# # Rework of the closing stage: finer loads of the expert rows, interleaved sums on the tensor engine, the final layer norm on the vector engine but for the root, half-row stores

A Trainium2 kernel in raw Bass, reviewed for correctness before it was run.

## The reference

~~~python
import math
import jax, jax.numpy as jnp
from jax import lax
import numpy as np
D_MODEL = 1024
BATCH = 1
SEQ = 512
DEPTH = 1
D_RWKV = D_MODEL
RWKV_HEAD = 64
RWKV_HEADS = D_RWKV // RWKV_HEAD
LORA_W = 64
LORA_A = 64
LORA_G = 128
DECAY_SCALE = math.exp(-0.5)
GN_EPS = 64e-5
D_CONV = D_MODEL
CONV_WIDTH = 31
N_EXPERTS = 64
TOP_K = 8
N_GROUPS = 8
TOPK_GROUPS = 4
D_EXPERT = 256
D_SHARED = 256
ROUTED_SCALE = 2.5
MOE_BLOCK = 1024
N_BRANCH = 2
LN_EPS = 1e-5
RW_SPLITS = (D_RWKV, D_RWKV, D_RWKV, LORA_W, LORA_W, LORA_A, LORA_A, LORA_G)
RW_COLS = sum(RW_SPLITS)
P_TOTAL = RW_COLS + 2 * D_CONV + N_BRANCH * D_MODEL
kernel_name = "hybrid_rwkv7_conformer_moe_encoder"
def layer_norm(x, w=None, b=None, eps=LN_EPS):
    xf = x.astype(jnp.float32)
    mu = jnp.mean(xf, -1, keepdims=True)
    var = jnp.mean(jnp.square(xf - mu), -1, keepdims=True)
    y = (xf - mu) * lax.rsqrt(var + eps)
    if w is not None:
        y = y * w.astype(jnp.float32) + b.astype(jnp.float32)
    return y.astype(x.dtype)
def centred_shift(p, mu_prev, mu_next):
    p_prev = jnp.pad(p, ((0, 0), (1, 0), (0, 0)))[:, :-1]
    p_next = jnp.pad(p, ((0, 0), (0, 1), (0, 0)))[:, 1:]
    return p + mu_prev * (p_prev - p) + mu_next * (p_next - p)
def wkv7_scan(r, w, k, v, kk, a, reverse):
    B, S, H, N = r.shape
    xs = tuple(jnp.swapaxes(t, 0, 1) for t in (r, w, k, v, kk, a))
    def step(state, inp):
        r_t, w_t, k_t, v_t, kk_t, a_t = inp
        s_kk = jnp.einsum('bhvk,bhk->bhv', state, kk_t)
        new = (state * w_t[:, :, None, :]
               - s_kk[..., None] * (kk_t * a_t)[:, :, None, :]
               + v_t[..., None] * k_t[:, :, None, :])
        read = state if reverse else new
        return new, jnp.einsum('bhvk,bhk->bhv', read, r_t)
    _, ys = lax.scan(step, jnp.zeros((B, H, N, N), jnp.float32), xs, reverse=reverse)
    return jnp.swapaxes(ys, 0, 1)
def rwkv7_branch(p_rw, w0, w_up, a0, a_up, g_up, k_k, k_a, r_k, lnx_w, lnx_b):
    B, S, _ = p_rw.shape
    H, N = RWKV_HEADS, RWKV_HEAD
    f32 = jnp.float32
    idx = np.cumsum(RW_SPLITS)[:-1].tolist()
    r, k, v, wl_f, wl_b, al_f, al_b, gl = jnp.split(p_rw.astype(f32), idx, axis=-1)
    heads = lambda t: t.reshape(B, S, H, N)
    g = jax.nn.sigmoid(gl) @ g_up.astype(f32)
    kk = heads(k * k_k.astype(f32))
    kk = kk / jnp.maximum(jnp.linalg.norm(kk, axis=-1, keepdims=True), 1e-12)
    r_h, v_h = heads(r), heads(v)
    outs = []
    ks = []
    for d, (wl, al) in enumerate(((wl_f, al_f), (wl_b, al_b))):
        decay = jnp.exp(-DECAY_SCALE * jax.nn.sigmoid(w0[d].astype(f32) + jnp.tanh(wl) @ w_up[d].astype(f32)))
        a = jax.nn.sigmoid(a0[d].astype(f32) + al @ a_up[d].astype(f32))
        k_d = k * (1.0 + (a - 1.0) * k_a.astype(f32))
        ks.append(k_d)
        outs.append(wkv7_scan(r_h, heads(decay), heads(k_d), v_h, kk, heads(a), reverse=(d == 1)))
    y = outs[0] + outs[1]
    mu = jnp.mean(y, -1, keepdims=True)
    var = jnp.mean(jnp.square(y - mu), -1, keepdims=True)
    y = ((y - mu) * lax.rsqrt(var + GN_EPS)).reshape(B, S, D_RWKV) * lnx_w.astype(f32) + lnx_b.astype(f32)
    bonus = jnp.sum(r_h * heads(ks[0]) * r_k.astype(f32), -1, keepdims=True) * v_h
    return (y + bonus.reshape(B, S, D_RWKV)) * g
def conformer_conv_branch(p_conv, conv_w, conv_b, cnorm_w, cnorm_b, cpw_w, cpw_b):
    h_a, h_b = jnp.split(p_conv, 2, axis=-1)
    h = h_a * jax.nn.sigmoid(h_b)
    pad = CONV_WIDTH // 2
    h = lax.conv_general_dilated(h, conv_w[:, None, :].astype(h.dtype), window_strides=(1,),
                                 padding=[(pad, pad)], dimension_numbers=('NWC', 'WIO', 'NWC'),
                                 feature_group_count=D_CONV) + conv_b
    h = jax.nn.silu(layer_norm(h, cnorm_w, cnorm_b))
    return h @ cpw_w + cpw_b
def token_mix(u, w_in, shift_mu, w0, w_up, a0, a_up, g_up, k_k, k_a, r_k, lnx_w, lnx_b,
              conv_w, conv_b, cnorm_w, cnorm_b, cpw_w, cpw_b, gate_b, w_o):
    proj = u @ w_in
    p_rw, p_conv, p_gate = jnp.split(proj, [RW_COLS, RW_COLS + 2 * D_CONV], axis=-1)
    p_rw = centred_shift(p_rw, shift_mu[0], shift_mu[1])
    y_a = rwkv7_branch(p_rw, w0, w_up, a0, a_up, g_up, k_k, k_a, r_k, lnx_w, lnx_b).astype(u.dtype)
    y_b = conformer_conv_branch(p_conv, conv_w, conv_b, cnorm_w, cnorm_b, cpw_w, cpw_b)
    g_a, g_b = jnp.split(jax.nn.sigmoid(p_gate + gate_b.reshape(-1)), N_BRANCH, axis=-1)
    return (g_a * y_a + g_b * y_b) @ w_o
def moe_ffn(u, router_w, router_b, exp_gate, exp_up, exp_down, sh_gate, sh_up, sh_down):
    B, S, D = u.shape
    T = B * S
    f32 = jnp.float32
    ut = u.reshape(T, D)
    scores = jax.nn.sigmoid(ut.astype(f32) @ router_w.astype(f32))
    sel = scores + router_b.astype(f32)
    grp = sel.reshape(T, N_GROUPS, N_EXPERTS // N_GROUPS)
    grp_score = jnp.sum(lax.top_k(grp, 2)[0], -1)
    _, gidx = lax.top_k(grp_score, TOPK_GROUPS)
    rows = jnp.arange(T)[:, None]
    gmask = jnp.zeros((T, N_GROUPS), bool).at[rows, gidx].set(True)
    emask = jnp.repeat(gmask, N_EXPERTS // N_GROUPS, axis=1)
    _, eidx = lax.top_k(jnp.where(emask, sel, -jnp.inf), TOP_K)
    w_sel = jnp.take_along_axis(scores, eidx, axis=1)
    w_sel = w_sel / jnp.sum(w_sel, -1, keepdims=True) * ROUTED_SCALE
    gate = jnp.zeros((T, N_EXPERTS), f32).at[rows, eidx].set(w_sel)
    blk = math.gcd(T, MOE_BLOCK)
    def expert_block(args):
        ub, gb = args
        h = jax.nn.silu(jnp.einsum('td,edf->tef', ub, exp_gate)) * jnp.einsum('td,edf->tef', ub, exp_up)
        h = h * gb[..., None].astype(h.dtype)
        return jnp.einsum('tef,efd->td', h, exp_down)
    routed = lax.map(expert_block, (ut.reshape(T // blk, blk, D), gate.reshape(T // blk, blk, N_EXPERTS)))
    shared = (jax.nn.silu(ut @ sh_gate) * (ut @ sh_up)) @ sh_down
    return (routed.reshape(T, D).astype(u.dtype) + shared).reshape(B, S, D)
def setup_inputs(seed: int = 0) -> dict:
    key = jax.random.key(seed)
    ks = iter(jax.random.split(key, 48))
    L, D, E, F, Fs = DEPTH, D_MODEL, N_EXPERTS, D_EXPERT, D_SHARED
    beta = (8.0 * DEPTH) ** -0.25
    nrm = lambda shape, s: jax.random.normal(next(ks), shape, jnp.float32) * s
    uni = lambda shape, lo, hi: jax.random.uniform(next(ks), shape, jnp.float32, lo, hi)
    gain = lambda shape: 1.0 + nrm(shape, 0.05)
    return {
        "x": nrm((BATCH, SEQ, D), 1.0),
        "c": nrm((BATCH, D), 1.0),
        "ada_w": nrm((L, D, 6 * D), 0.5 * D ** -0.5),
        "ada_b": nrm((L, 6 * D), 0.02),
        "w_in": nrm((L, D, P_TOTAL), D ** -0.5),
        "shift_mu": uni((L, 2, RW_COLS), 0.0, 0.5),
        "w0": uni((L, 2, D_RWKV), -5.0, 1.0),
        "w_up": nrm((L, 2, LORA_W, D_RWKV), 0.1),
        "a0": nrm((L, 2, D_RWKV), 0.2),
        "a_up": nrm((L, 2, LORA_A, D_RWKV), 0.5 * LORA_A ** -0.5),
        "g_up": nrm((L, LORA_G, D_RWKV), LORA_G ** -0.5),
        "k_k": 0.85 + nrm((L, D_RWKV), 0.05),
        "k_a": gain((L, D_RWKV)),
        "r_k": nrm((L, RWKV_HEADS, RWKV_HEAD), 0.1),
        "lnx_w": gain((L, D_RWKV)),
        "lnx_b": nrm((L, D_RWKV), 0.02),
        "conv_w": nrm((L, CONV_WIDTH, D_CONV), CONV_WIDTH ** -0.5),
        "conv_b": nrm((L, D_CONV), 0.02),
        "cnorm_w": gain((L, D_CONV)),
        "cnorm_b": nrm((L, D_CONV), 0.02),
        "cpw_w": nrm((L, D_CONV, D), beta * D_CONV ** -0.5),
        "cpw_b": nrm((L, D), 0.02),
        "gate_b": nrm((L, N_BRANCH, D), 0.1),
        "w_o": nrm((L, D, D), beta * D ** -0.5),
        "ln1_w": gain((L, D)),
        "ln1_b": nrm((L, D), 0.02),
        "router_w": nrm((L, D, E), D ** -0.5),
        "router_b": nrm((L, E), 0.01),
        "exp_gate": nrm((L, E, D, F), D ** -0.5),
        "exp_up": nrm((L, E, D, F), D ** -0.5),
        "exp_down": nrm((L, E, F, D), beta * F ** -0.5),
        "sh_gate": nrm((L, D, Fs), D ** -0.5),
        "sh_up": nrm((L, D, Fs), D ** -0.5),
        "sh_down": nrm((L, Fs, D), beta * Fs ** -0.5),
        "ln2_w": gain((L, D)),
        "ln2_b": nrm((L, D), 0.02),
    }
def reference(x, c, ada_w, ada_b, w_in, shift_mu, w0, w_up, a0, a_up, g_up, k_k, k_a, r_k,
              lnx_w, lnx_b, conv_w, conv_b, cnorm_w, cnorm_b, cpw_w, cpw_b, gate_b, w_o,
              ln1_w, ln1_b, router_w, router_b, exp_gate, exp_up, exp_down,
              sh_gate, sh_up, sh_down, ln2_w, ln2_b):
    alpha = (2.0 * DEPTH) ** 0.25
    for l in range(DEPTH):
        mod = jax.nn.silu(c) @ ada_w[l] + ada_b[l]
        sh1, sc1, gt1, sh2, sc2, gt2 = jnp.split(mod[:, None, :], 6, axis=-1)
        u1 = layer_norm(x) * (1.0 + sc1) + sh1
        mix = token_mix(u1, w_in[l], shift_mu[l], w0[l], w_up[l], a0[l], a_up[l], g_up[l],
                        k_k[l], k_a[l], r_k[l], lnx_w[l], lnx_b[l], conv_w[l], conv_b[l],
                        cnorm_w[l], cnorm_b[l], cpw_w[l], cpw_b[l], gate_b[l], w_o[l])
        x = layer_norm(alpha * x + (1.0 + gt1) * mix, ln1_w[l], ln1_b[l])
        u2 = layer_norm(x) * (1.0 + sc2) + sh2
        ffn = moe_ffn(u2, router_w[l], router_b[l], exp_gate[l], exp_up[l], exp_down[l],
                      sh_gate[l], sh_up[l], sh_down[l])
        x = layer_norm(alpha * x + (1.0 + gt2) * ffn, ln2_w[l], ln2_b[l])
    return x
_drawn_inputs = setup_inputs
def setup_inputs(seed=0):
    import zlib
    import numpy as np
    out = dict(_drawn_inputs(seed))
    spreads = {}
    factors = {'lnx_b': 2.804, 'conv_b': 2.867, 'cnorm_b': 3.016, 'ln2_b': 2.943, 'cnorm_w': 2.823}
    for name, (base, spread) in spreads.items():
        noise = np.random.default_rng([zlib.crc32(name.encode()), seed]).standard_normal(out[name].shape)
        drawn = base * np.exp(spread * noise) if base else spread * noise
        out[name] = __import__('jax').numpy.asarray(drawn.astype(out[name].dtype))
    for name, factor in factors.items():
        out[name] = (out[name] * factor).astype(out[name].dtype)
    return out
~~~

## The kernel before

This version passed the check below.

Parts that the change does not touch are left out, as marked.

~~~python
from contextlib import ExitStack
import math
import concourse.bass as bass
from concourse import mybir
F32 = mybir.dt.float32
I32 = mybir.dt.int32
F32R = mybir.dt.float32r
ALU = mybir.AluOpType
ACT = mybir.ActivationFunctionType
AX_X = mybir.AxisListType.X
P = 128
T = 512
D = 1024
KC = D // P
TT = T // P
CW = 31
PAD = CW // 2
LN_EPS = 1e-5
RW_COLS = 3 * D + 4 * 64 + 128
MODS = 6
RW_TILES = RW_COLS // P
NPAR = 8
# ... lines 23 to 44 left out
class Scope:
# ... lines 46 to 51 left out
    def sb(self, name, shape, dt=F32):
        return self.ctx.enter_context(self.nc.sbuf_tensor(f"{self.stage}_{name}", list(shape), dt))
    def ps(self, name, shape=(P, 512)):
        return self.ctx.enter_context(self.nc.psum_tensor(f"{self.stage}_{name}", list(shape), F32))
    def sem(self, name):
        self.sems.append(self.nc.alloc_semaphore(f"{self.stage}_{name}"))
        return self.sems[-1]
HD = 64
C = 64
LEVELS = 6
MASKS = {"mlow": (LEVELS - 1, C // 2), "mup": (LEVELS - 1, C // 2), "mg": (2, 2, C), "side": (2,), "eye": (C,),
# ... lines 63 to 107 left out
N_COLS, N_PAR = 6, 7
def modulation_and_norm(nc, g, x, c, ada_w, ada_b, shift_mu, conv_w, conv_b, cnorm_w, cnorm_b, cpw_b, gate_b,
                        w0, a0, k_k, k_a, r_k, lnx_w, lnx_b, w_in):
    with ExitStack() as ctx:
        s = Scope(nc, ctx, "mod")
        GROUP = 512
        NG = 2 * D // GROUP
# ... lines 115 to 143 left out
        ROW_LOADS = 15
        BIAS_ROW = N_COLS * KC + 2 * RW_TILES
# ... lines 146 to 305 left out
RKV = ("r", "k", "v")
TILES = [(kind, i) for i in range(KC) for kind in ("hb", "ha")] \
# ... lines 308 to 310 left out
N_U = len(TILES)
TILES += [("cpw", n) for n in range(KC)]
RAW, SPLIT, BANKS_P, N_ST = 5, 4, 5, 4
MOD_AFTER = list(range(20, 44, 3))
# ... lines 315 to 334 left out
def projections_and_conv(nc, g, ada_w, ada_b, w_in, cpw_w, w_up, a_up):
    with ExitStack() as ctx:
        s = Scope(nc, ctx, "proj")
        N = len(TILES)
        quota, ends = tap_plan()
        E_CONV = ends[-1]
# ... lines 341 to 344 left out
        QRI, KB = [g["QRI0"], g["QRI1"]], [g["KB0"], g["KB1"]]
# ... lines 346 to 350 left out
        MG = 4 * D // KC
        MC = MG // P
# ... lines 353 to 371 left out
        S = {n: s.sem(n) for n in names}
# ... lines 373 to 467 left out
        def _(pe):
# ... lines 469 to 501 left out
            def variance():
                pe.wait_ge(S["cent"], KC)
                for k in range(KC):
                    pe.wait_ge(S["sq_done"], k + 1)
                    ins = nc.tensor.matmul(pstat[:], g["mean1024"][:], hsq[:, k], start=(k == 0), stop=(k == KC - 1))
                ins.then_inc(S["var_done"], 1)
            def norm_kk():
                pe.wait_ge(S["kk_sq"], 1)
# ... lines 510 to 544 left out
        def _(act):
# ... lines 546 to 550 left out
            def evict(n):
# ... lines 552 to 558 left out
                elif kind == "ga":
                    nc.scalar.activation(wait_stored(act, n), src, ACT.Sigmoid, bias=cols[:, 4, i:i + 1]).then_inc(out, 1)
                elif kind == "gb":
                    nc.scalar.activation(gb[:, i], src, ACT.Sigmoid, bias=cols[:, 5, i:i + 1]).then_inc(out, 1)
                elif kind in RKV or kind == "lora":
                    tile = TILE0[kind] + i
                    nc.scalar.activation(wait_stored(act, n), src, ACT.Copy, scale=mu[:, 2, tile:tile + 1]).then_inc(S["base_done"], 1)
            def read_part(c):
                act.wait_ge(S["mod_done"], c + 1)
                if c >= 2:
                    act.wait_ge(S["part_read"], c - 1)
                nc.scalar.activation(part[:, c % 2], pmod[:], ACT.Copy).then_inc(S["part_done"], 1)
            def squares():
                for k in range(KC):
                    act.wait_ge(S["cent"], k + 1)
                    nc.scalar.activation(hsq[:, k], hc[:, k], ACT.Square).then_inc(S["sq_done"], 1)
            def root():
                act.wait_ge(S["var_done"], 1)
                nc.scalar.activation(rs[:], pstat[:], ACT.Sqrt, bias=g["eps"][:, 0:1]).then_inc(S["std_done"], 1)
            def silu(ks):
                for k in ks:
# ... lines 580 to 588 left out
            def squares_kk():
                act.wait_ge(S["inb_in"], 48)
                act.wait_ge(S["mod_done"], KC)
                nc.scalar.activation(kk0, inb0[:, 1], ACT.Copy, scale=par[:, 0, 4:5]).then_inc(S["kk_done"], 1)
                nc.scalar.activation(sq2, inb0[:, 1], ACT.Square, scale=par[:, 0, 4:5]).then_inc(S["kk_sq"], 1)
            def root_kk():
                act.wait_ge(S["ss_done"], 1)
                act.wait_ge(S["var_done"], 1)
                nc.scalar.activation(nrm, pmod[:], ACT.Sqrt).then_inc(S["root_done"], 1)
            def tanh_parts(d):
                act.wait_ge(S["zw"], 2 * d + 2)
                nc.scalar.activation(tw[d], pmod[:], ACT.Tanh, scale=0.5, bias=par[:, 0, d:d + 1]).then_inc(S["th"], 1)
                nc.scalar.activation(ta[d], prow[:], ACT.Tanh, scale=0.5, bias=par[:, 0, 2 + d:3 + d]).then_inc(S["th"], 1)
            def exps(d):
                act.wait_ge(S["edone"], d + 1)
# ... lines 604 to 607 left out
                ch(nc.scalar.activation(tw[d], tw[d], ACT.Exp))
                nc.scalar.activation(Ls[d], Ls[d], ACT.Exp, scale=-1.0).then_inc(S["exps"], 1)
            for n in range(N):
                if n == N_U:
# ... lines 612 to 620 left out
                if n == 4 * KC:
                    act.wait_ge(S["lora_in"], 64)
                    nc.scalar.activation(lo[:, 2], lo[:, 2], ACT.Sigmoid).then_inc(S["lo_tanh"], 1)
                if n == E_CONV + 2:
                    squares_kk()
# ... lines 626 to 628 left out
                if n == E_CONV + 8:
                    nc.scalar.activation(lo[:, 0], lo[:, 0], ACT.Tanh).then_inc(S["lo_tanh"], 1)
                if n == E_CONV + 10:
                    tanh_parts(0)
# ... lines 633 to 643 left out
        def _(v):
# ... lines 645 to 651 left out
            def evict(n):
# ... lines 653 to 658 left out
                elif kind in RKV or kind == "lora":
                    tile = slice(TILE0[kind] + i, TILE0[kind] + i + 1)
                    to = st[:, slot_of[n][0]]
                    v.wait_ge(S["base_done"], len([m for m in range(n + 1) if TILES[m][0] in (*RKV, "lora")]))
                    ch(nc.vector.scalar_tensor_tensor(to[:, 1:T], src[:, 0:T - 1], mu[:, 0, tile], to[:, 1:T], ALU.mult, ALU.add))
                    nc.vector.scalar_tensor_tensor(to[:, 0:T - 1], src[:, 1:T], mu[:, 1, tile], to[:, 0:T - 1],
# ... lines 665 to 669 left out
            def taps(count):
                for _ in range(count):
# ... lines 672 to 680 left out
                    else:
                        ch.wait(0 if at == 2 * CW - 1 else 1)
                        ins = nc.vector.scalar_tensor_tensor(hc[:, k], src, cwT[:, k, j:j + 1], hc[:, k], ALU.mult, ALU.add)
                        if j < CW - 1:
# ... lines 685 to 687 left out
            def centre():
                v.wait_ge(S["mean_done"], 1)
                for k in range(KC):
                    nc.vector.tensor_tensor(hc[:, k], hc[:, k], pstat[:], ALU.subtract).then_inc(S["cent"], 1)
            def normal():
                v.wait_ge(S["rs_done"], 1)
# ... lines 694 to 700 left out
            def split_h():
                for k in range(KC):
                    v.wait_ge(S["h_high"], k + 1)
                    nc.vector.tensor_tensor(u_lo[:, k], hc[:, k], u_hi[:, k].bitcast(F32), ALU.subtract).then_inc(S["h_split"], 1)
            for k in range(4, KC):
                nc.vector.tensor_tensor(u_lo[:, k], g["u1T"][:, k], u_hi[:, k].bitcast(F32), ALU.subtract).then_inc(S["u_split"], 1)
            ch.mark(nc.vector.memset(hp[:, :, 0:PAD], 0.0))
            ch.mark(nc.vector.memset(hp[:, :, PAD + T:], 0.0))
            ch.wait()
            for n in range(2, SPLIT):
                low(n)
            for n in range(N + 1):
# ... lines 713 to 726 left out
                if n == E_CONV + 4:
                    v.wait_ge(S["std_done"], 1)
                    nc.vector.reciprocal(rs[:], rs[:]).then_inc(S["rs_done"], 1)
                if n == E_CONV + 5:
                    normal()
                if n == E_CONV + 6:
# ... lines 733 to 735 left out
                    for d in range(2):
                        ch.mark(nc.vector.tensor_copy(QRI[d][:, 2], g["eye"][:].unsqueeze(1).broadcast_to([P, NCH, C])))
                    ch.wait()
                if n == E_CONV + 11:
                    scan(0)
                if n == E_CONV + 13:
                    scan(1)
def constants(nc, g):
    with ExitStack() as ctx:
# ... lines 745 to 748 left out
        def _(pool):
            nc.gpsimd.memset(g["ident"][:], 0.0).then_inc(ms, 1)
            nc.gpsimd.memset(g["cz"][:], 0.0).then_inc(done, 1)
            nc.gpsimd.memset(g["sel"][:, 0:7], 0.0).then_inc(done, 1)
# ... lines 753 to 760 left out
NCH = T // C
PAIRS = D // P
JOBS = 2 * PAIRS
DS = math.exp(-0.5)
GN_EPS = 64e-5
HALF_C = C // 2
QUAD = NCH // 2
STEPS = LEVELS - 1
UNITS = 2
HEADS = [slice(h * HD, (h + 1) * HD) for h in range(2)]
FILL = {0: {"A1": (("T0", 0), ("AC", 0)), "B1": (("TQ", 0), ("SUMS", 0)), "A2": (("Z", 1), ("SS", 0)), "B2": (("Z", 2), ("TV", 0)),
# ... lines 772 to 802 left out
def rwkv(nc, g, w_up, a_up, g_up):
    uses = UnitUses().use
    with ExitStack() as ctx:
# ... lines 806 to 819 left out
        GC = g["GC"]
        QRI, KB = [g["QRI0"], g["QRI1"]], [g["KB0"], g["KB1"]]
# ... lines 822 to 828 left out
        W, AC, RP = (s.sb(n, [P, NCH, 2, C]) for n in ("W", "AC", "RP"))
# ... lines 830 to 840 left out
        S = {n: s.sem(n) for n in names}
# ... lines 842 to 848 left out
        def two(ap):
            return ap.rearrange("p (b i) t -> p b (i t)", b=2)
        def wait_full(eng, key):
            u, n = uses[key]
            eng.wait_ge(full[u], n + 1)
            return unit[u]
        def wait_read(eng, key):
            u, n = uses[key]
            eng.wait_ge(free[u], n + 1)
        def now_read(ins, key):
            ins.then_inc(free[uses[key][0]], 1)
        @block.sync
        def _(sp):
# ... lines 862 to 876 left out
            def load_fin(p):
                if p >= 2:
                    sp.wait_ge(S["merged"], p - 1)
                sp.dma_start(fin[p % 2][:, 0], g["gate"][0, p]).then_inc(fin_ready[p % 2], 16)
                sp.dma_start(fin[p % 2][:, 1], g["yb"][p]).then_inc(fin_ready[p % 2], 16)
            load_inputs(1)
            load_gate(0)
# ... lines 884 to 894 left out
        def _(pool):
# ... lines 896 to 898 left out
            def decay_and_rate(q):
# ... lines 900 to 912 left out
                pool.wait_ge(S["logw"], q + 1)
                nc.gpsimd.tensor_tensor(Es[:], Ls[:], lw[:], ALU.subtract).then_inc(S["edone"], 1)
                if d == 0:
                    pool.wait_ge(S["kk_rn"], 4 * (p + 1))
# ... lines 917 to 936 left out
            def level_masks():
                for d, (low, high) in enumerate(((mlow, mup), (mup, mlow))):
                    last = mj[d][:, STEPS]
                    ch.mark(nc.gpsimd.memset(last, 0.0))
                    for b in range(2):
                        at = side[:, b:b + 1]
                        ch.mark(nc.gpsimd.tensor_scalar(mj[d][:, 0, b], high[:, 0], at, -1.0, ALU.mult, ALU.mult))
                        ch.mark(nc.gpsimd.tensor_scalar(mj[d][:, 1:STEPS, b], low[:, 1:STEPS], at, -1.0, ALU.mult, ALU.mult))
                    ch.wait()
                    ch.mark(nc.gpsimd.memset(mj[d][:, STEPS, d], -1.0))
                    ch.wait()
                    ch.mark(nc.gpsimd.tensor_scalar(mj[d][:, STEPS, d], mj[d][:, STEPS, d], side[:, 1 - d:2 - d], None, ALU.mult))
                ch.wait()
                pool.sem_inc(S["masks"], 1)
            def add_identity(q):
# ... lines 952 to 972 left out
        def _(pe):
# ... lines 974 to 1033 left out
            def values(key):
                _, J, _ = key
# ... lines 1036 to 1157 left out
        def _(act):
            ch = Chain(act, S["achain"])
            def copied(key, dst, src, scale=1.0):
                now_read(nc.scalar.activation(dst, src, ACT.Copy, scale=scale), key)
            def squares(p):
                act.wait_ge(in_ready[p % 2], 48 * (p // 2 + 1))
                nc.scalar.activation(kk[p % 2][:], inb[p % 2][:, 1], ACT.Copy, scale=par[:, p, 4:5]).then_inc(S["kk_done"], 1)
                nc.scalar.activation(sq2[:], inb[p % 2][:, 1], ACT.Square, scale=par[:, p, 4:5]).then_inc(S["kk_sq"], 1)
            def tanh_parts(key):
                q = key[1]
# ... lines 1168 to 1170 left out
                now_read(nc.scalar.activation(ta[:], o[:, 1], ACT.Tanh, scale=0.5, bias=par[:, p, 2 + d:3 + d]), key)
                ch.wait()
                wait_read(act, key)
                act.sem_inc(S["th"], 1)
# ... lines 1175 to 1191 left out
            def next_state(J, n):
                c = order(J % 2)[n]
                act.wait_ge(S["s_full"], 7 * J + n + 1)
                nc.scalar.activation(Sb[:, (n + 1) % 2], sbank[:, c * C:(c + 1) * C], ACT.Copy,
                                     scale=GC[:, J % 4, c:c + 1]).then_inc(S["s_ready"], 1)
            def square_centred(p):
                act.wait_ge(S["cent"], p + 1)
# ... lines 1199 to 1203 left out
            def fill(J, at):
                for key in fills(J, at):
# ... lines 1206 to 1210 left out
                    elif name == "AC":
                        o = wait_full(act, key)
                        ch.mark(nc.scalar.activation(AC[:, 0:QUAD].rearrange("p u a t -> p (u a t)"), o[:, 0], ACT.Copy))
                        copied(key, AC[:, QUAD:NCH].rearrange("p u a t -> p (u a t)"), o[:, 1])
                        ch.wait()
                    elif name == "SUMS":
                        next_state(n, 0)
                    elif name == "TQ":
                        copied(key, W[:, :, 0].rearrange("p (h i) t -> p h i t", h=2), by_head(wait_full(act, key)))
                    elif name == "MV":
                        copied(key, W[:, :, 1], wait_full(act, key)[:, 0].rearrange("p (n t) -> p n t", n=NCH), scale=-1.0)
                    elif name == "TB":
                        copied(key, RBs[n % 2][:, :, 1].rearrange("p (h i) t -> p h i t", h=2), by_head(wait_full(act, key)))
# ... lines 1224 to 1250 left out
            copied(("AC", JOBS - 1, 0), AC[:, QUAD:NCH].rearrange("p u a t -> p (u a t)"), o[:, 1])
            ch.wait()
            for n in range(NCH - 1):
                next_state(JOBS - 1, n)
# ... lines 1255 to 1257 left out
        def _(v):
# ... lines 1259 to 1301 left out
            def centre(key):
# ... lines 1303 to 1305 left out
                v.sem_inc(S["cent"], 1)
            def merge(p, part):
                if part == 0:
                    ch.wait()
                    ch(nc.vector.tensor_tensor(yn[:], yf[:], rstd[:], ALU.mult))
                elif part == 1:
# ... lines 1312 to 1316 left out
                else:
                    v.wait_ge(fin_ready[p % 2], 32 * (p // 2 + 1))
                    nc.vector.tensor_tensor(g["u1T"][:, p], yn[:], fin[p % 2][:, 1], ALU.add).then_inc(S["merged"], 1)
            v.wait_ge(S["masks"], 1)
            gram_read(("GB", 0, 0))
# ... lines 1322 to 1380 left out
E = 64
F_EXP = 256
GROUPS, PER_GROUP = 8, 8
TOP_GROUPS, TOP_K = 4, 8
ROUTED_SCALE = 2.5
ALPHA = 2.0 ** 0.25
BF16 = mybir.dt.bfloat16
MAX_BLOCKS = (T * TOP_K - E) // P + E
SLOTS = 2
TRIPS = (MAX_BLOCKS - 1) // 2
OVER = MAX_BLOCKS - E + 3
NBT = E + OVER
BIG = 1e30
NO_ROW = 65536
GRP, GCOLS = 3, 4
FIRST_OWN, OWN = 7, 4
ON_PE = 5
def row_of(vec):
    return vec.partition_broadcast(P)
def mix_and_route(nc, g, x, w_o, ln1_w, ln1_b, router_w, router_b, sh_gate, sh_up, sh_down):
    with ExitStack() as ctx:
# ... lines 1402 to 1423 left out
        A = s.sb("A", [P, TT, E])
# ... lines 1425 to 1437 left out
        M = s.sb("M", [E, OVER])
# ... lines 1439 to 1449 left out
        def _(sp):
# ... lines 1451 to 1454 left out
            for n, vec in enumerate((mod[2 * D:3 * D], ln1_w[0], ln1_b[0], mod[4 * D:5 * D], mod[3 * D:4 * D])):
                sp.dma_start(rows[:, n], row_of(vec)).then_inc(rows_in, 16)
            sp.dma_start(rw[:], router_w[0].rearrange("(k p) n -> p k n", p=P)).then_inc(rt_in, 16)
            sp.dma_start(rb[:], row_of(router_b[0])).then_inc(rt_in, 16)
# ... lines 1459 to 1463 left out
            sp.wait_ge(mixed, TT)
            sp.dma_start(g["shd"], sh_down[0].rearrange("(c p) n -> p c n", p=P)).then_inc(shd_in, 16)
            sp.wait_ge(u2_out, 16 * TT)
            sp.wait_ge(shd_in, 16)
        @block.gpsimd
        def _(pool):
# ... lines 1470 to 1493 left out
            for t in range(TT):
                pool.wait_ge(u2_normed, t + 1)
                nc.gpsimd.tensor_tensor(xs[:, t], u2n[:, t % 2], rows[:, 3], ALU.mult).then_inc(scaled, 1)
                pool.wait_ge(scaled, t + 1)
                nc.gpsimd.tensor_tensor(xs[:, t], xs[:, t], rows[:, 4], ALU.add).then_inc(u2_ready, 1)
        @block.tensor
        def _(pe):
# ... lines 1501 to 1545 left out
            pe.wait_ge(nb_ready, 1)
            nc.tensor.matmul(bank[0][0:E, 0:1], upto[0:E, 0:E], nb[:], start=True, stop=True).then_inc(ci_done, 1)
            shared_up(1, 1)
            pe.wait_ge(m_ready, 1)
            nc.tensor.matmul(bank[1][:, 0:OVER], ones[0:E], M[:], start=True, stop=True)
            nc.tensor.matmul(bank[1][:, E:E + OVER], nbr[:], M[:], start=True, stop=True)
            nc.tensor.matmul(bank[1][:, P:P + 1], nbr[:], ones[0:E, 0:1], start=True, stop=True).then_inc(eb_done, 1)
        @block.scalar
        def _(act):
            for n in range(2 * TT):
                act.wait_ge(var1, n + 1)
                nc.scalar.activation(rstd[:, n:n + 1], mv[:, 1:2], ACT.Sqrt, bias=g["eps"][:, 0:1]).then_inc(std1, 1)
            for t in range(TT):
                act.wait_ge(logit, TT)
                nc.scalar.activation(sc[:, t], bank[2][:, t * E:(t + 1) * E], ACT.Sigmoid).then_inc(score, 1)
            for f in range(2):
                act.wait_ge(h_done, 2 * f + 1)
                nc.scalar.activation(hs[:, f], bank[4 + 2 * f][:], ACT.Silu).then_inc(sh_silu, 1)
        @block.vector
        def _(v):
# ... lines 1566 to 1570 left out
            def norm(src, dst, n):
                for h in range(2):
                    ch.mark(nc.vector.bn_stats(st[:, h], src[:, h * 512:(h + 1) * 512]))
                ch.wait()
                nc.vector.bn_aggr(mv[:], st[:]).then_inc(var1, 1)
                v.wait_ge(std1, n + 1)
                ch(nc.vector.reciprocal(rstd[:, n:n + 1], rstd[:, n:n + 1]))
                return nc.vector.tensor_scalar(dst, src, mv[:, 0:1], rstd[:, n:n + 1], ALU.subtract, ALU.mult)
            for t in range(TT):
                v.wait_ge(mixed, t + 1)
                for h in range(2):
                    hs_ = slice(h * 512, (h + 1) * 512)
                    nc.vector.tensor_tensor(tmp[:, hs_], bank[2 * t + h][:], rows[:, 0, hs_], ALU.mult).then_inc(mix_read, 1)
                v.wait_ge(mix_read, 2 * t + 2)
                ch(nc.vector.scalar_tensor_tensor(xs[:, t], xs[:, t], ALPHA, tmp[:], ALU.mult, ALU.add))
# ... lines 1586 to 1588 left out
                if t >= 2:
                    v.wait_ge(u2_ready, t - 1)
                norm(g["x1"][:, t], u2n[:, t % 2], 2 * t + 1).then_inc(u2_normed, 1)
            for n in range(2 * TT):
                t, h = n // 2, n % 2
                v.wait_ge(tp_done, n + 1)
                nc.vector.tensor_copy(u2T[:, 4 * h:4 * h + 4, t * P:(t + 1) * P],
                                      bank[n % 2][:].rearrange("p (k t) -> p k t", k=4)).then_inc(tp_read, 1)
            v.wait_ge(rt_in, 32)
            v.wait_ge(consts, 4 + SLOTS)
            for t in range(TT):
                v.wait_ge(score, t + 1)
                ch(nc.vector.tensor_tensor(sel[:, t], sc[:, t], rb[:], ALU.add))
                for q in range(GROUPS):
                    ch.mark(nc.vector.max(m8[:, t, q], sel[:, t, q * PER_GROUP:(q + 1) * PER_GROUP]))
                ch.wait()
                ch(nc.vector.tensor_tensor(gsx[:, t, 4:12], m8[:, t, :, 0], m8[:, t, :, 1], ALU.add))
                ch(nc.vector.max(t8[:, t], gsx[:, t]))
# ... lines 1607 to 1620 left out
            def shared_product(f):
                v.wait_ge(h_done, 2 * f + 2)
                v.wait_ge(sh_silu, f + 1)
                nc.vector.tensor_tensor(hT[:, f], hs[:, f], bank[5 + 2 * f][:], ALU.mult).then_inc(up_read, 1)
            v.wait_ge(mixed, TT)
            shared_product(0)
            v.wait_ge(cnt_done, 1)
            for j in range(3):
                ch.mark(nc.vector.tensor_scalar(cnt[:, j:j + 1], bank[2][0:E, 0:1], float(P * (j + 1)), None, ALU.is_gt))
            ch.wait()
            ch(nc.vector.tensor_reduce(nb[:], cnt[:], AX_X, ALU.add))
            v.sem_inc(nb_ready, 1)
# ... lines 1633 to 1656 left out
def moe(nc, g, exp_gate, exp_up, exp_down, ln2_w, ln2_b):
    with ExitStack() as ctx:
# ... lines 1659 to 1665 left out
        S_ = s.sb("S", [P, TT, P], BF16)
# ... lines 1667 to 1683 left out
        block = ctx.enter_context(nc.Block())
        def count(eng):
            return eng.value_load(g["table"][0:1, NBT:NBT + 1], min_val=E - 1, max_val=MAX_BLOCKS - 1)
        def expert(eng, b):
            return bass.ds(eng.value_load(g["table"][0:1, bass.ds(b, 1)], min_val=0, max_val=E - 1), 1)
        def blocks(eng, first, body, last):
            m = count(eng)
            first()
# ... lines 1692 to 1732 left out
        def _(pool):
            def gather(b, q):
                hold(pool, i_ready, b + 1, held)
                pool.indirect_dma_start(out=xg[q][:], out_offset=None, in_=g["u2d"][:],
                                        in_offset=bass.IndirectOffsetOnAxis(ap=idx[q][:, 0:1], axis=0),
                                        bounds_check=T - 1, oob_is_err=False).then_inc(gathered[q], 16)
            def scatter_rows(q):
                pool.indirect_dma_start(out=g["ybuf"][:], out_offset=bass.IndirectOffsetOnAxis(ap=sidx[q][:, 0:1], axis=0),
# ... lines 1741 to 1746 left out
            for q in range(SLOTS):
                nc.gpsimd.memset(xg[q][:], 0.0).then_inc(x_zero, 1)
                nc.gpsimd.memset(y[q][:], 0.0).then_inc(y_zero, 1)
                nc.gpsimd.memset(sidx[q][:], T * TOP_K).then_inc(y_zero, 1)
            pool.wait_ge(x_zero, SLOTS)
            for q in range(SLOTS):
# ... lines 1753 to 1839 left out
        def _(act):
# ... lines 1841 to 1852 left out
            def silu(b):
                act.wait_ge(h_done, b + 1)
                nc.scalar.activation(hs[:], pH[:, 0:F_EXP], ACT.Silu).then_inc(silu_done, 1)
            def read_hidden(b):
                act.wait_ge(h_turned, b + 1)
                nc.scalar.activation(hT[:], pT[:, 0:2 * P].rearrange("p (f t) -> p f t", f=2), ACT.Copy).then_inc(h_read, 1)
            def read_y(b, q, n):
                act.wait_ge(d_done, 2 * b + 3)
                act.wait_ge(i_ready, b + 1)
                act.wait_ge(scattered[q], 16 * (n + 1))
                nc.scalar.activation(y[q][:, 0:512], pY[0][:], ACT.Copy, scale=val[:, bass.ds(b, 1), 2]).then_inc(y0_read, 1)
            high(0, 0, 0)
            read_x(0)
# ... lines 1866 to 1883 left out
        def _(v):
            ch = Chain(v, dch)
            def match(b, q):
# ... lines 1887 to 1890 left out
                for t in range(TT):
                    ins = nc.vector.tensor_scalar(S_[:, t], g["place"][:], pos[:, t:t + 1], None, ALU.is_equal)
                    if t < TT - 1:
                        ch.mark(ins)
                ch.wait()
                ins.then_inc(s_built, 1)
            def rows(b, q):
                v.wait_ge(i_done, b + 1)
                ch(nc.vector.tensor_reduce(val[:, bass.ds(b, 1)].rearrange("p a c -> p (a c)"), pI[:, 0:GRP * GCOLS].rearrange("p (a c) -> p a c", a=GRP), AX_X, ALU.add))
# ... lines 1900 to 1907 left out
            def x_low(b):
                for h in range(2):
                    v.wait_ge(x_high, 2 * b + h + 1)
                    nc.vector.tensor_tensor(x_lo[:, 4 * h:4 * h + 4], pX[h][:].rearrange("p (k t) -> p k t", k=4),
                                            x_hi[:, 4 * h:4 * h + 4].bitcast(F32), ALU.subtract).then_inc(x_split, 1)
            def product(b):
                v.wait_ge(silu_done, b + 1)
                nc.vector.tensor_tensor(hm[:], hs[:], pH[:, F_EXP:2 * F_EXP], ALU.mult).then_inc(hm_done, 1)
            def read_y(b, q, n):
                v.wait_ge(scattered[q], 16 * (n + 1))
                v.wait_ge(d_done, 2 * b + 4)
                ch.mark(nc.vector.tensor_scalar(sidx[q][:], val[:, bass.ds(b, 1), 1], float(NO_ROW), None, ALU.add))
                nc.vector.tensor_scalar(y[q][:, 512:D], pY[1][:], val[:, bass.ds(b, 1), 2], None, ALU.mult).then_inc(y1_read, 1)
            for b in range(2):
                match(b, b)
                rows(b, b)
            match(2, 0)
            low(0, 0)
            x_low(0)
            rows(2, 0)
            def first():
                match(3, 1)
                low(1, 1)
                product(0)
                x_low(1)
                rows(3, 1)
            def body(b, p, i):
                ch.enter(b - 1, 7)
                match(b + 3, 1 - p)
                low(b + 1, 1 - p)
                product(b)
                x_low(b + 1)
                rows(b + 3, 1 - p)
                read_y(b - 1, 1 - p, i + (p - 1))
                assert ch.n - ch.start == ch.length, ch.n - ch.start
                ch.n = ch.start
            def last(b, i):
                ch.enter(b - 1, 7)
                product(b)
                read_y(b - 1, 0, i)
                read_y(b, 1, i)
                v.wait_ge(y1_read, b + 2)
            blocks(v, first, body, last)
            v.wait_ge(rows_in, 48)
            nc.vector.tensor_scalar(g["last_rows"][:, 0], g["last_rows"][:, 0], 1.0, None, ALU.add)
def last_norm(nc, g, out):
    with ExitStack() as ctx:
        s = Scope(nc, ctx, "last")
        rows = g["last_rows"]
        yb = s.sb("yb", [P, TT, TOP_K, D])
        acc = s.sb("acc", [P, TT, D])
        st = s.sb("st", [P, TT, 2, 6])
        mv = s.sb("mv", [P, TT, 2])
        rstd, shift = s.sb("rstd", [P, TT]), s.sb("shift", [P, TT])
        bank = [s.ps(f"bank{i}") for i in range(8)]
        (normed, scaled, last_ready, var_done, std_done, ready, out_ready, stored, dve, summed, paired) = (s.sem(n) for n in (
            "normed scaled last_ready var_done std_done ready out_ready stored dve summed paired").split())
        yb_in = [s.sem(f"yb_in{n}") for n in range(2 * TT)]
        block = ctx.enter_context(nc.Block())
        @block.sync
        def _(sp):
            y3 = g["ybuf"].rearrange("(t k) d -> t k d", k=TOP_K)
            for t in range(TT):
                sp.dma_start(yb[:, t, ON_PE:], y3[t * P:(t + 1) * P, ON_PE:]).then_inc(yb_in[2 * t + 1], 16)
                sp.dma_start(yb[:, t, 0:ON_PE], y3[t * P:(t + 1) * P, 0:ON_PE]).then_inc(yb_in[2 * t], 16)
            for t in range(TT):
                if t < TT - 1:
                    sp.wait_ge(out_ready, t + 1)
                else:
                    sp.wait_ge(last_ready, 1)
                sp.dma_start(out[0, t * P:(t + 1) * P], acc[:, t]).then_inc(stored, 16)
            sp.wait_ge(stored, 16 * TT)
        @block.tensor
        def _(pe):
            for t in range(TT):
                for h in range(2):
                    for f in range(2):
                        nc.tensor.matmul(bank[2 * t + h][:], g["u1T"][:, f, t * P:(t + 1) * P],
                                         g["shd"][:, f, h * 512:(h + 1) * 512], start=(f == 0), stop=False)
            for t in range(TT):
                pe.wait_ge(yb_in[2 * t], 16)
                for h in range(2):
                    for k in range(ON_PE):
                        ins = nc.tensor.matmul(bank[2 * t + h][:], g["ident"][:], yb[:, t, k, h * 512:(h + 1) * 512],
                                               start=False, stop=(k == ON_PE - 1))
                    ins.then_inc(summed, 1)
        @block.scalar
        def _(act):
            for t in range(TT):
                act.wait_ge(var_done, t + 1)
                nc.scalar.activation(rstd[:, t:t + 1], mv[:, t, 1:2], ACT.Sqrt, bias=g["eps"][:, 0:1]).then_inc(std_done, 1)
                act.wait_ge(ready, t + 1)
                nc.scalar.activation(acc[:, t], acc[:, t], ACT.Identity, scale=rstd[:, t:t + 1], bias=shift[:, t:t + 1]) \
                  .then_inc(normed, 1)
        @block.vector
        def _(v):
            ch = Chain(v, dve)
            for t in range(TT):
                v.wait_ge(yb_in[2 * t + 1], 16)
                if t < TT - 1:
                    v.wait_ge(paired, t + 1)
                else:
                    ch(nc.vector.tensor_tensor(yb[:, t, ON_PE], yb[:, t, ON_PE], yb[:, t, ON_PE + 1], ALU.add))
                ch(nc.vector.tensor_tensor(acc[:, t], yb[:, t, ON_PE], yb[:, t, TOP_K - 1], ALU.add))
                for h in range(2):
                    v.wait_ge(summed, 2 * t + h + 1)
                    hs = slice(h * 512, (h + 1) * 512)
                    ch.mark(nc.vector.tensor_tensor(acc[:, t, hs], acc[:, t, hs], bank[2 * t + h][:], ALU.add))
                ch.wait()
                ch(nc.vector.tensor_tensor(acc[:, t], acc[:, t], rows[:, 0], ALU.mult))
                ch(nc.vector.scalar_tensor_tensor(acc[:, t], g["x1"][:, t], ALPHA, acc[:, t], ALU.mult, ALU.add))
                for h in range(2):
                    ch.mark(nc.vector.bn_stats(st[:, t, h], acc[:, t, h * 512:(h + 1) * 512]))
                ch.wait()
                nc.vector.bn_aggr(mv[:, t], st[:, t]).then_inc(var_done, 1)
                v.wait_ge(std_done, t + 1)
                ch(nc.vector.reciprocal(rstd[:, t:t + 1], rstd[:, t:t + 1]))
                nc.vector.scalar_tensor_tensor(shift[:, t:t + 1], mv[:, t, 0:1], -1.0, rstd[:, t:t + 1], ALU.mult, ALU.mult) \
                  .then_inc(ready, 1)
            v.wait_ge(normed, TT)
            t = TT - 1
            ch(nc.vector.tensor_tensor(acc[:, t], acc[:, t], rows[:, 1], ALU.mult))
            nc.vector.tensor_tensor(acc[:, t], acc[:, t], rows[:, 2], ALU.add).then_inc(last_ready, 1)
        @block.gpsimd
        def _(pool):
            def shift_rows(t):
                pool.wait_ge(normed, t + 1)
                nc.gpsimd.tensor_tensor(acc[:, t], acc[:, t], rows[:, 1], ALU.mult).then_inc(scaled, 1)
                pool.wait_ge(scaled, t + 1)
                nc.gpsimd.tensor_tensor(acc[:, t], acc[:, t], rows[:, 2], ALU.add).then_inc(out_ready, 1)
            for t in range(TT - 1):
                pool.wait_ge(yb_in[2 * t + 1], 16)
                nc.gpsimd.tensor_tensor(yb[:, t, ON_PE], yb[:, t, ON_PE], yb[:, t, ON_PE + 1], ALU.add).then_inc(paired, 1)
                if t >= 1:
                    shift_rows(t - 1)
            shift_rows(TT - 2)
_INS = """x c ada_w ada_b w_in shift_mu w0 w_up a0 a_up g_up k_k k_a r_k lnx_w lnx_b conv_w conv_b cnorm_w
cnorm_b cpw_w cpw_b gate_b w_o ln1_w ln1_b router_w router_b exp_gate exp_up exp_down sh_gate sh_up sh_down
ln2_w ln2_b""".split()
def hybrid_encoder_layer(nc, a, out):
    with ExitStack() as ctx:
        ctx.enter_context(nc.allow_non_contiguous_dma("columns of parameters"))
        def sb(name, shape, dt=F32):
            return ctx.enter_context(nc.sbuf_tensor(name, shape, dt))
        g = {
            "u1T": sb("u1T", [P, KC, T]),
            "ident": sb("ident", [P, P]),
            "mean1024": sb("mean1024", [P, P]),
            "eps": sb("eps", [P, 2]),
            "cz": sb("cz", [P, KC, 32]),
            "sel": sb("sel", [P, 15]),
        }
        for name, shape in (("mod", (1, MODS * D)), ("rkv", (3, KC, P, T)), ("lora", (3, P, T)), ("gate", (2, KC, P, T)),
                            ("yb", (KC, P, T)), ("u2d", (T, D)), ("ybuf", (T * TOP_K, D))):
            g[name] = nc.dram_tensor(f"scratch_{name}", shape, F32, kind="Internal").ap()
        with ExitStack() as until_scan:
            for name, shape in MASKS.items():
                g[name] = until_scan.enter_context(nc.sbuf_tensor(name, [P, *shape], F32))
            for name, shape in (("cols", (N_COLS, KC)), ("mu", (3, RW_TILES)), ("cwT", (KC, CW)), ("par", (PAIRS, NPAR)),
                                ("lnx", (2, PAIRS))):
                g[name] = until_scan.enter_context(nc.sbuf_tensor(name, [P, *shape], F32))
            constants(nc, g)
            for name, shape in (("pre", (2 * KC * 512,)), ("lo", (3, T)), ("inb0", (3, T)), ("wst0", (2, P)), ("GC", (4, NCH))):
                g[name] = until_scan.enter_context(nc.sbuf_tensor(name, [P, *shape], F32))
            pre, at = g["pre"], 0
            for name, shape in (("QRI0", (3, NCH, C)), ("QRI1", (3, NCH, C)), ("KB0", (2, NCH, C)), ("KB1", (2, NCH, C)),
                                ("kd", (2, T)), ("sq", (T,)), ("kk0", (T,))):
                size = math.prod(shape)
                part = pre[:, at:at + size]
                g[name] = (part if len(shape) == 1 else part.rearrange("p (a b) -> p a b", a=shape[0]) if len(shape) == 2 else
                           part.rearrange("p (n a c) -> p n a c", n=shape[0], a=shape[1]))
                at += size
            with ExitStack() as until_products:
                for name, n, dt in (("w", RAW, F32), ("w_hi", SPLIT, F32R), ("w_lo", SPLIT, F32R)):
                    g[name] = until_products.enter_context(nc.sbuf_tensor(name, [P, n, KC, P], dt))
                for name in ("u_hi", "u_lo"):
                    g[name] = until_products.enter_context(nc.sbuf_tensor(name, [P, KC, T], F32R))
                modulation_and_norm(nc, g, *[a[n] for n in (
                    "x", "c", "ada_w", "ada_b", "shift_mu", "conv_w", "conv_b", "cnorm_w", "cnorm_b", "cpw_b", "gate_b",
                    "w0", "a0", "k_k", "k_a", "r_k", "lnx_w", "lnx_b", "w_in")])
                projections_and_conv(nc, g, *[a[n] for n in ("ada_w", "ada_b", "w_in", "cpw_w", "w_up", "a_up")])
# ... lines 2089 to 2102 left out
def kernel(**inputs):
# ... lines 2104 to 2108 left out
    for name in _INS:
        arr = _np.ascontiguousarray(inputs[name])
        arrays[f"in_{name}"] = arr
        args[name] = nc.dram_tensor(f"in_{name}", arr.shape, mybir.dt.from_np(arr.dtype), kind="ExternalInput").ap()
    out = nc.dram_tensor("out", (1, T, D), F32, kind="ExternalOutput").ap()
# ... lines 2114 to 2117 left out
~~~

## The change

The closing stage adds eight expert rows and the shared expert's output per token, applies the gate and the residual, normalises and stores. The change cuts each tile's load into pieces with their own semaphores, ordered as the consumers need them, so that the tensor engine can start earlier, most finely on the last tile. It takes GpSimd out of the stage and folds the norm into two fused vector operations, with the mean subtracted while ScalarE computes the root. Output leaves in half rows as soon as each half is ready.

~~~diff
--- before.py
+++ after.py
@@ -1957,91 +1957,94 @@
         yb = s.sb("yb", [P, TT, TOP_K, D])
         acc = s.sb("acc", [P, TT, D])
         st = s.sb("st", [P, TT, 2, 6])
         mv = s.sb("mv", [P, TT, 2])
-        rstd, shift = s.sb("rstd", [P, TT]), s.sb("shift", [P, TT])
+        rstd = s.sb("rstd", [P, TT])
         bank = [s.ps(f"bank{i}") for i in range(8)]
-        (normed, scaled, last_ready, var_done, std_done, ready, out_ready, stored, dve, summed, paired) = (s.sem(n) for n in (
-            "normed scaled last_ready var_done std_done ready out_ready stored dve summed paired").split())
-        yb_in = [s.sem(f"yb_in{n}") for n in range(2 * TT)]
+        var_done, std_done, out_ready, stored, dve, summed = (s.sem(n) for n in "var_done std_done out_ready stored dve summed".split())
+        pieces = [((0, 2), (5, 8), (2, 5))] * (TT - 1) + [((0, 2), (5, 7), (2, 3), (7, 8), (3, 4), (4, 5))]
+        yb_in = [[s.sem(f"yb_in{t}_{n}") for n in range(len(pieces[t]))] for t in range(TT)]
+        halves = (slice(0, 512), slice(512, D))
         block = ctx.enter_context(nc.Block())
+        def landed(eng, t, k):
+            n, = (n for n, (lo, hi) in enumerate(pieces[t]) if lo <= k < hi)
+            if k == pieces[t][n][0]:
+                eng.wait_ge(yb_in[t][n], 16)
         @block.sync
         def _(sp):
             y3 = g["ybuf"].rearrange("(t k) d -> t k d", k=TOP_K)
             for t in range(TT):
-                sp.dma_start(yb[:, t, ON_PE:], y3[t * P:(t + 1) * P, ON_PE:]).then_inc(yb_in[2 * t + 1], 16)
-                sp.dma_start(yb[:, t, 0:ON_PE], y3[t * P:(t + 1) * P, 0:ON_PE]).then_inc(yb_in[2 * t], 16)
+                for n, (lo, hi) in enumerate(pieces[t]):
+                    sp.dma_start(yb[:, t, lo:hi], y3[t * P:(t + 1) * P, lo:hi]).then_inc(yb_in[t][n], 16)
             for t in range(TT):
-                if t < TT - 1:
-                    sp.wait_ge(out_ready, t + 1)
-                else:
-                    sp.wait_ge(last_ready, 1)
-                sp.dma_start(out[0, t * P:(t + 1) * P], acc[:, t]).then_inc(stored, 16)
-            sp.wait_ge(stored, 16 * TT)
+                for h in range(2):
+                    sp.wait_ge(out_ready, 2 * t + h + 1)
+                    sp.dma_start(out[0, t * P:(t + 1) * P, halves[h]], acc[:, t, halves[h]]).then_inc(stored, 16)
+            sp.wait_ge(stored, 32 * TT)
         @block.tensor
         def _(pe):
-            for t in range(TT):
+            def shared(t):
                 for h in range(2):
                     for f in range(2):
-                        nc.tensor.matmul(bank[2 * t + h][:], g["u1T"][:, f, t * P:(t + 1) * P],
-                                         g["shd"][:, f, h * 512:(h + 1) * 512], start=(f == 0), stop=False)
+                        nc.tensor.matmul(bank[2 * t + h][:], g["u1T"][:, f, t * P:(t + 1) * P], g["shd"][:, f, halves[h]],
+                                         start=(f == 0), stop=False)
+            shared(0)
+            shared(1)
             for t in range(TT):
-                pe.wait_ge(yb_in[2 * t], 16)
-                for h in range(2):
-                    for k in range(ON_PE):
-                        ins = nc.tensor.matmul(bank[2 * t + h][:], g["ident"][:], yb[:, t, k, h * 512:(h + 1) * 512],
+                for k in range(ON_PE):
+                    landed(pe, t, k)
+                    for h in range(2):
+                        ins = nc.tensor.matmul(bank[2 * t + h][:], g["ident"][:], yb[:, t, k, halves[h]],
                                                start=False, stop=(k == ON_PE - 1))
-                    ins.then_inc(summed, 1)
+                        if k == ON_PE - 1:
+                            ins.then_inc(summed, 1)
+                if t + 2 < TT:
+                    shared(t + 2)
         @block.scalar
         def _(act):
             for t in range(TT):
                 act.wait_ge(var_done, t + 1)
                 nc.scalar.activation(rstd[:, t:t + 1], mv[:, t, 1:2], ACT.Sqrt, bias=g["eps"][:, 0:1]).then_inc(std_done, 1)
-                act.wait_ge(ready, t + 1)
-                nc.scalar.activation(acc[:, t], acc[:, t], ACT.Identity, scale=rstd[:, t:t + 1], bias=shift[:, t:t + 1]) \
-                  .then_inc(normed, 1)
         @block.vector
         def _(v):
             ch = Chain(v, dve)
+            def both(op):
+                for h in halves:
+                    ch.mark(op(h))
+                ch.wait()
             for t in range(TT):
-                v.wait_ge(yb_in[2 * t + 1], 16)
-                if t < TT - 1:
-                    v.wait_ge(paired, t + 1)
+                landed(v, t, ON_PE)
+                ch(nc.vector.tensor_tensor(acc[:, t], yb[:, t, ON_PE], yb[:, t, ON_PE + 1], ALU.add))
+                landed(v, t, ON_PE + 2)
+                ch(nc.vector.tensor_tensor(acc[:, t], acc[:, t], yb[:, t, ON_PE + 2], ALU.add))
+                if t in (0, TT - 1):
+                    ch(nc.vector.tensor_tensor(acc[:, t], acc[:, t], rows[:, 0], ALU.mult))
+                    ch(nc.vector.scalar_tensor_tensor(acc[:, t], g["x1"][:, t], ALPHA, acc[:, t], ALU.mult, ALU.add))
+                    for h in range(2):
+                        part = yb[:, t, ON_PE, halves[h]]
+                        v.wait_ge(summed, 2 * t + h + 1)
+                        ch(nc.vector.tensor_tensor(part, bank[2 * t + h][:], rows[:, 0, halves[h]], ALU.mult))
+                        ch(nc.vector.tensor_tensor(acc[:, t, halves[h]], acc[:, t, halves[h]], part, ALU.add))
+                        ch.mark(nc.vector.bn_stats(st[:, t, h], acc[:, t, halves[h]]))
                 else:
-                    ch(nc.vector.tensor_tensor(yb[:, t, ON_PE], yb[:, t, ON_PE], yb[:, t, ON_PE + 1], ALU.add))
-                ch(nc.vector.tensor_tensor(acc[:, t], yb[:, t, ON_PE], yb[:, t, TOP_K - 1], ALU.add))
-                for h in range(2):
-                    v.wait_ge(summed, 2 * t + h + 1)
-                    hs = slice(h * 512, (h + 1) * 512)
-                    ch.mark(nc.vector.tensor_tensor(acc[:, t, hs], acc[:, t, hs], bank[2 * t + h][:], ALU.add))
-                ch.wait()
-                ch(nc.vector.tensor_tensor(acc[:, t], acc[:, t], rows[:, 0], ALU.mult))
-                ch(nc.vector.scalar_tensor_tensor(acc[:, t], g["x1"][:, t], ALPHA, acc[:, t], ALU.mult, ALU.add))
-                for h in range(2):
-                    ch.mark(nc.vector.bn_stats(st[:, t, h], acc[:, t, h * 512:(h + 1) * 512]))
+                    for h in range(2):
+                        v.wait_ge(summed, 2 * t + h + 1)
+                        ch.mark(nc.vector.tensor_tensor(acc[:, t, halves[h]], acc[:, t, halves[h]], bank[2 * t + h][:], ALU.add))
+                    ch.wait()
+                    ch(nc.vector.tensor_tensor(acc[:, t], acc[:, t], rows[:, 0], ALU.mult))
+                    ch(nc.vector.scalar_tensor_tensor(acc[:, t], g["x1"][:, t], ALPHA, acc[:, t], ALU.mult, ALU.add))
+                    for h in range(2):
+                        ch.mark(nc.vector.bn_stats(st[:, t, h], acc[:, t, halves[h]]))
                 ch.wait()
                 nc.vector.bn_aggr(mv[:, t], st[:, t]).then_inc(var_done, 1)
+                v.wait_ge(var_done, t + 1)
+                both(lambda h: nc.vector.scalar_tensor_tensor(acc[:, t, h], acc[:, t, h], mv[:, t, 0:1], rows[:, 1, h],
+                                                              ALU.subtract, ALU.mult))
                 v.wait_ge(std_done, t + 1)
                 ch(nc.vector.reciprocal(rstd[:, t:t + 1], rstd[:, t:t + 1]))
-                nc.vector.scalar_tensor_tensor(shift[:, t:t + 1], mv[:, t, 0:1], -1.0, rstd[:, t:t + 1], ALU.mult, ALU.mult) \
-                  .then_inc(ready, 1)
-            v.wait_ge(normed, TT)
-            t = TT - 1
-            ch(nc.vector.tensor_tensor(acc[:, t], acc[:, t], rows[:, 1], ALU.mult))
-            nc.vector.tensor_tensor(acc[:, t], acc[:, t], rows[:, 2], ALU.add).then_inc(last_ready, 1)
-        @block.gpsimd
-        def _(pool):
-            def shift_rows(t):
-                pool.wait_ge(normed, t + 1)
-                nc.gpsimd.tensor_tensor(acc[:, t], acc[:, t], rows[:, 1], ALU.mult).then_inc(scaled, 1)
-                pool.wait_ge(scaled, t + 1)
-                nc.gpsimd.tensor_tensor(acc[:, t], acc[:, t], rows[:, 2], ALU.add).then_inc(out_ready, 1)
-            for t in range(TT - 1):
-                pool.wait_ge(yb_in[2 * t + 1], 16)
-                nc.gpsimd.tensor_tensor(yb[:, t, ON_PE], yb[:, t, ON_PE], yb[:, t, ON_PE + 1], ALU.add).then_inc(paired, 1)
-                if t >= 1:
-                    shift_rows(t - 1)
-            shift_rows(TT - 2)
+                for h in halves:
+                    nc.vector.scalar_tensor_tensor(acc[:, t, h], acc[:, t, h], rstd[:, t:t + 1], rows[:, 2, h],
+                                                   ALU.mult, ALU.add).then_inc(out_ready, 1)
 _INS = """x c ada_w ada_b w_in shift_mu w0 w_up a0 a_up g_up k_k k_a r_k lnx_w lnx_b conv_w conv_b cnorm_w
 cnorm_b cpw_w cpw_b gate_b w_o ln1_w ln1_b router_w router_b exp_gate exp_up exp_down sh_gate sh_up sh_down
 ln2_w ln2_b""".split()
 def hybrid_encoder_layer(nc, a, out):
~~~

## The check

The check is the build for the chip, then a run in the instruction-level simulator with its race detector on. The run must end, and the outputs must be finite and agree with the reference within bounds. The ways it can end:

A. it passes
B. a data race: two accesses to the same memory (SBUF, PSUM or DRAM) that nothing orders, a PSUM bank conflict among them
C. a semaphore race: a wait that different increments can meet, or an increment or clear that is not ordered with a wait and can change what the wait sees
D. deadlock or hang: instructions wait on each other for ever, whether the build finds the cycle, the simulator stops, or the run times out
E. NaN or inf turns up in an output or on the way
F. wrong values: finite, but they differ from the reference by more than the check allows
G. a read of memory that was never written or still holds another tile's data, or an access out of bounds
H. the build refuses the kernel: no space, an operand or instruction that the hardware rules do not allow, or a check of the builder such as low-precision accumulation
I. the chip stops the program with an error

## The review, before the run

**Loads and their waits.** `pieces` covers rows 0 to 7 exactly once in both forms: (0,2),(5,8),(2,5) for t = 0..2, and (0,2),(5,7),(2,3),(7,8),(3,4),(4,5) for t = 3. The unpacking `n, = (...)` therefore always finds one piece.
- SP and `landed` index `yb_in[t][n]` by the same enumeration. Each semaphore gets one DMA and one wait for 16.
- PE walks k = 0..4. It waits at k = 0 and 2 for early tiles, and at 0, 2, 3, 4 for the last. Row 1, and rows 3 and 4 of early tiles, ride on a piece already awaited.
- Vector calls `landed` at 5 and 7. For t < 3 the second call emits nothing, because (5,8) has landed. For t = 3 it waits for (7,8), and rows 5 and 6 came with (5,7).

**PSUM.** Bank 2t+h holds one group: `shared` opens it with `start=(f == 0)`, then five identity matmuls run with `start=False`.
- Putting k outside h interleaves two groups, but in two different banks, so neither start clears the other's written bits.
- `shared(0)`, `shared(1)`, then `shared(t + 2)` after tile t cover t = 0..3, each before its own sums.
- `summed` rises on k = 4, first for h = 0 and then for h = 1. Vector waits `2 * t + h + 1`, so it reads a closed bank while PE is in another. No bank is used twice in the stage.

**Vector chain.**
- Each in-place update of `acc` is wrapped in `ch(...)`, or marked and followed by `ch.wait()`.
- The scratch `part = yb[:, t, ON_PE, halves[h]]` overwrites row 5. Its DMA has been awaited, its only reader finished under `ch`, and PE reads rows 0 to 4 only.
- `bn_stats` of half 0 is marked. The next `ch` writes other bytes, and `ch.wait()` precedes `bn_aggr`.
- `mv` is read after `v.wait_ge(var_done, t + 1)`. ScalarE reads the same tile's variance after the same count; two readers do not conflict.
- `rstd` column t goes from ScalarE to `reciprocal` across `std_done`, then to the last operation under `ch`.
- `both` calls its lambda at once, so the captured `t` is current.

**Stores.** `out_ready` rises twice per tile in vector program order, and SP waits `2 * t + h + 1`. The DMA reads one half while vector writes the other. Eight stores add 128 to `stored`, which equals `32 * TT`.

**Deadlock.** SP issues all 15 loads before its first wait. PE depends only on loads, vector on loads, PE and ScalarE, and ScalarE on vector's `var_done`, which precedes vector's `std_done` wait. There is no cycle.

**Numerics.** For t = 0 and 3 the result is (y5+y6+y7)·r0 + ALPHA·x1 + bank·r0, the same sum distributed. The norm is ((a − mean)·w)·rstd + b, where `rows[:, 1]` and `rows[:, 2]` keep their old roles as gain and bias. ScalarE still adds eps before the root.

**Build and memory.** `shift` is gone, so SBUF use falls slightly. Semaphores go from 19 to 21. Each vector operation has at most one PSUM input. `bn_stats` still takes 512 elements. Half-row stores have contiguous runs of 2 KiB. No GpSimd body remains in this block, and no remaining line waits on the semaphores that were removed. `u1T`, `shd`, `x1` and `last_rows` are only read here, as before.

**Least trusted place.** It is the reuse of row 5 as scratch in the branch `if t in (0, TT - 1)`, since it writes into a DMA destination. The first sum waits for exactly that DMA and completes before the overwrite, so the place holds. The unseen bodies of `Chain` and `Scope` leave a small remainder; their use here matches their use in the passing version.

Chances: A 93%, B 2%, C 1%, D 1%, E 0.5%, F 1%, G 0.5%, H 1%, I 0%.

Forecast: A

## The result

The version passed the check. It also gave the right result on a Trainium2 chip.

## Why

The check passed and the chip gave the right result, so what needs explaining is why each risky place holds. No run with a part left out is shown. Every broken variant named below is not run.

**Arrival of the expert rows.** The producer and the consumers index the same lists. SP issues one DMA per piece with `.then_inc(yb_in[t][n], 16)`, and `landed` waits for 16 on the semaphore of the piece that starts at row k. The last tile is the tight case. Its piece (5,7) carries rows 5 and 6 but not row 7, so `landed(v, t, ON_PE + 2)` must emit a wait there, and it does because 7 opens piece (7,8). If the second `landed` call had been dropped, early tiles would still have been covered by (5,8), while the last tile would have read row 7 with nothing to order the read. Giving each piece its own semaphore also matters. The Trainium skill, page "DMA: Bandwidth & Descriptors", states that with two DMAs in flight on one semaphore, a wait for the first one's count can be met by increments of the second. `stored` is shared by eight stores, but it is awaited only at the full `32 * TT`, 128, so no partial count is used.

**Interleaved sums in PSUM.** With k outside h, the groups for h = 0 and h = 1 are open together. Each output is 512 fp32 columns, a whole bank, and `bank[2 * t + h]` differs for every pair, so eight groups use eight banks once each. The Trainium skill, page "PSUM — Partial Sum Buffer", says that a start clears the written bits of the whole bank on the quadrants it writes. Two such groups in one bank would therefore have lost a partial sum. Only `shared` starts a group, and it runs before that tile's identity matmuls in PE order: `shared(0)` and `shared(1)` first, then `shared(t + 2)` after tile t.

**Reading the sums.** PE raises `summed` on k = 4 for h = 0 and then for h = 1. Vector waits `2 * t + h + 1`, and by then PE has no more work on that bank.

**Row 5 as scratch.** In the branch `if t in (0, TT - 1)`, `part = yb[:, t, ON_PE, halves[h]]` is overwritten. Its DMA was awaited by `landed(v, t, ON_PE)`, its only reader is the first sum under `ch`, and PE reads rows 0 to 4 only. The overwrite of each half also follows the wait on `summed` for that half, which PE's last matmul on the half raises.

**The norm.** `v.wait_ge(var_done, t + 1)` stands between `bn_aggr` and the subtraction of the mean on the same engine. The Trainium skill, page "VectorE: DVE Perf Modes", reports that a per-partition statistic from `tensor_reduce` is read stale by the next operation when no semaphore stands between the two. ScalarE writes `rstd` meanwhile, and vector takes it only after `std_done`. The value is ((a − mean)·w)·rstd + b, the same norm as before with the factors in another order.

**Stores.** Each final operation raises `out_ready` once, and SP waits `2 * t + h + 1` before it stores that half. Using the first half's value, `2 * t + 1`, for both halves would have let the second store start before its data was written.

**Not settled.** The body of `Chain` and part of `Scope` are left out, so the claim that `ch(...)` and `ch.wait()` wait for everything marked rests on their use and on the passing result. The margin to the error bound and any gain in speed are not shown.

## On a chip

A simulator pass leaves open whether real engine and DMA timing exposes an ordering that the simulator did not, and how fast the stage runs. The stated chip result settles the first for the run made, since the output was right. It rests on that result alone, and nothing shown gives a time.

## The review in hindsight

The forecast was right. The deciding step was the walk through `pieces` with real row numbers, which showed that on the last tile vector waits for (7,8) while "rows 5 and 6 came with (5,7)". With it went the bank count, "but in two different banks, so neither start clears the other's written bits". The review named the reuse of row 5 as the least trusted place and closed it with three facts: the awaited DMA, the chained reader and PE's range of rows.

One sentence is too broad: "Each in-place update of `acc` is wrapped in `ch(...)`, or marked and followed by `ch.wait()`." The last `scalar_tensor_tensor` of each half carries only `.then_inc(out_ready, 1)`. It is safe because no later vector instruction touches that half and SP waits on `out_ready`; the review states that wait under the stores.

## What to carry to other kernels

When one load is cut into pieces, walk each consumer over the row numbers of every piece list, the irregular one above all, and check that each first use of a piece is ordered after that piece's load, for instance by a wait on that piece's own semaphore, or on a shared one at its full total. When accumulation loops are swapped so that several groups are open together, count the banks and check that no group's start falls in a bank where another is open on the quadrants that the start writes. When a landed buffer becomes scratch, list all its readers on every engine and find what finishes each before the overwrite.
